# A change to a kernel

A Trainium2 kernel in Tile for eight cores. Each change is traced through the code before it is run; then its result is given, and at the end why.

## The inputs

From the reference program:

~~~python
D_MODEL = 1024
BATCH = 1
SEQ = 256
DEPTH = 1
HEAD_DIM = 64
N_FOX_HEADS = D_MODEL // 128
N_DIFF_HEADS = D_MODEL // 256
DIFF_V_DIM = 2 * HEAD_DIM
FOX_WIDTH = N_FOX_HEADS * HEAD_DIM
DIFF_QK_WIDTH = N_DIFF_HEADS * 2 * HEAD_DIM
DIFF_WIDTH = N_DIFF_HEADS * DIFF_V_DIM
MIX_WIDTH = FOX_WIDTH + DIFF_WIDTH
FOX_Q0 = 0
FOX_K0 = FOX_Q0 + FOX_WIDTH
FOX_V0 = FOX_K0 + FOX_WIDTH
FOX_F0 = FOX_V0 + FOX_WIDTH
DIFF_Q0 = FOX_F0 + N_FOX_HEADS
DIFF_K0 = DIFF_Q0 + DIFF_QK_WIDTH
DIFF_V0 = DIFF_K0 + DIFF_QK_WIDTH
IN_WIDTH = DIFF_V0 + DIFF_WIDTH
BLOCK_Q = 128
NUM_BUCKETS = 32
MAX_DISTANCE = 128
N_EXPERTS = 32
TOP_K = 4
D_FF = D_MODEL
SWIGLU_ALPHA = 1.702
SWIGLU_LIMIT = 7.0
MOE_BLOCK = 256
PLE_DIM = 256
NORM_EPS = 1e-6
NEG_INF = -1e30
kernel_name = 'hybrid_fox_diffattn_moe_ple'
_drawn_inputs = setup_float32
def setup_float32(seed: int = 0) -> dict:
    key = jax.random.key(0)
    ks = jax.random.split(key, 26)
    f32 = jnp.float32
    nrm = lambda k, shape, s: jax.random.normal(k, shape, f32) * s
    gain = lambda k, shape: 1.0 + 0.02 * jax.random.normal(k, shape, f32)
    return {
        'x': nrm(ks[0], (BATCH, SEQ, D_MODEL), 1.0),
        'p': nrm(ks[1], (DEPTH, BATCH, SEQ, PLE_DIM), 1.0),
        'rel_bias': nrm(ks[2], (NUM_BUCKETS, N_DIFF_HEADS), 0.3),
        'g_attn': gain(ks[3], (DEPTH, D_MODEL)),
        'w_in': nrm(ks[4], (DEPTH, D_MODEL, IN_WIDTH), D_MODEL ** -0.5),
        'b_f': 3.0 + 0.5 * jax.random.normal(ks[5], (DEPTH, N_FOX_HEADS), f32),
        'g_fox_q': gain(ks[6], (DEPTH, HEAD_DIM)),
        'g_fox_k': gain(ks[7], (DEPTH, HEAD_DIM)),
        'g_diff_q': gain(ks[8], (DEPTH, HEAD_DIM)),
        'g_diff_k': gain(ks[9], (DEPTH, HEAD_DIM)),
        'lambda_q1': nrm(ks[10], (DEPTH, HEAD_DIM), 0.1),
        'lambda_k1': nrm(ks[11], (DEPTH, HEAD_DIM), 0.1),
        'lambda_q2': nrm(ks[12], (DEPTH, HEAD_DIM), 0.1),
        'lambda_k2': nrm(ks[13], (DEPTH, HEAD_DIM), 0.1),
        'g_subln': gain(ks[14], (DEPTH, DIFF_V_DIM)),
        'w_out': nrm(ks[15], (DEPTH, MIX_WIDTH, D_MODEL), MIX_WIDTH ** -0.5),
        'g_mlp': gain(ks[16], (DEPTH, D_MODEL)),
        'w_router': nrm(ks[17], (DEPTH, D_MODEL, N_EXPERTS), D_MODEL ** -0.5),
        'b_router': nrm(ks[18], (DEPTH, N_EXPERTS), 0.01),
        'w1': nrm(ks[19], (DEPTH, N_EXPERTS, D_MODEL, 2 * D_FF), D_MODEL ** -0.5),
        'b1': nrm(ks[20], (DEPTH, N_EXPERTS, 2 * D_FF), 0.01),
        'w2': nrm(ks[21], (DEPTH, N_EXPERTS, D_FF, D_MODEL), D_FF ** -0.5),
        'b2': nrm(ks[22], (DEPTH, N_EXPERTS, D_MODEL), 0.01),
        'g_ple': gain(ks[23], (DEPTH, D_MODEL)),
        'w_ple_gate': nrm(ks[24], (DEPTH, D_MODEL, D_MODEL), D_MODEL ** -0.5),
        'w_ple_proj': nrm(ks[25], (DEPTH, PLE_DIM, D_MODEL), PLE_DIM ** -0.5),
    }
def setup_float32(seed=0):
    import zlib
    import numpy as np
    out = dict(_drawn_inputs(seed))
    spreads = {}
    factors = {'g_fox_q': 5.014,
     'g_fox_k': 5.149,
     'lambda_q1': 6.816,
     'g_subln': 2.746,
     'b1': 8.0,
     'b2': 8.0,
     'g_ple': 200.0,
     'b_router': 2.892}
    for name, (base, spread) in spreads.items():
        noise = np.random.default_rng([zlib.crc32(name.encode()), seed]).standard_normal(out[name].shape)
        drawn = base * np.exp(spread * noise) if base else spread * noise
        out[name] = __import__('jax').numpy.asarray(drawn.astype(out[name].dtype))
    for name, factor in factors.items():
        out[name] = (out[name] * factor).astype(out[name].dtype)
    return out
def setup_inputs():
    return {k: jnp.asarray(v).astype(jnp.bfloat16) for k, v in setup_float32(0).items()}
~~~

## The kernel

This version passes the check below. Parts that the changes do not touch are left out, as marked.

~~~python
import math
import ml_dtypes
import numpy as np
import concourse.bass as bass
from concourse import mybir
BF = mybir.dt.bfloat16
F32 = mybir.dt.float32
I32 = mybir.dt.int32
ACT = mybir.ActivationFunctionType
ALU = mybir.AluOpType
AX = mybir.AxisListType
EX = ("core_a", "core_b", "hbm")
# ... lines 13 to 15 left out
W_BUFS = 14
# ... lines 17 to 33 left out
def _consts():
    i = np.arange(128)
    ident = np.eye(128)
    anti = np.eye(128)[::-1]
    mask = np.where(i[None, :] <= i[:, None], 0.0, NEG)
    su = (i[:, None] < i[None, :]).astype(np.float64)
    ones = np.ones((128, 128))
    iota = np.tile(np.arange(256)[None, :], (128, 1)).astype(np.float64)
    si = np.zeros((128, 2, 32))
# ... lines 43 to 59 left out
def kernel(tc, ins, outs):
    nc = tc.nc
    V, A, T, G, SP = nc.vector, nc.scalar, nc.tensor, nc.gpsimd, nc.sync
    PSUM = bass.MemoryType.PSUM
    out = outs[0]
    x, p_in, w_in = ins["x"][0], ins["p"][0, 0], ins["w_in"][0]
    w_out, w_rt = ins["w_out"][0], ins["w_router"][0]
    w1, b1, w2, b2 = ins["w1"][0], ins["b1"][0], ins["w2"][0], ins["b2"][0]
# ... lines 68 to 71 left out
    sp_pid = SP.partition_id()
    g_pid = G.partition_id()
# ... lines 74 to 76 left out
    A.preload_act_table_set("natural_log_exp_and_others")
    import contextlib
    st = contextlib.ExitStack()
    with st:
        cst = st.enter_context(tc.sbuf_pool(name="cst", bufs=1))
        wst = st.enter_context(tc.sbuf_pool(name="wst", bufs=W_BUFS))
        dr = st.enter_context(tc.tile_pool(name="dr", bufs=1, space=bass.MemoryType.DRAM))
        st.enter_context(tc.manual_schedule())
# ... lines 85 to 91 stand in the diff
        onesf = cst.tile([128, 128], F32, name="onesf")
        VT = cst.tile([128, 32], F32, name="VT")
        b1g = cst.tile([128, 32], F32, name="b1g")
        b1l = cst.tile([128, 32], F32, name="b1l")
        b2s = cst.tile([4, 1024], BF, name="b2s")
        pp = cst.tile([128, 256], F32, name="pp")
        br_t = cst.tile([128, 32], BF, name="br_t")
        epst = cst.tile([128, 1], F32, name="epst")
        wpj = cst.tile([128, 2, 1024], BF, name="wpj")
        p_sb = cst.tile([32, 256], BF, name="p_sb")
        ident = ck[:, 0:128]
        anti = ck[:, 128:256]
        maskc = ck[:, 256:384]
        su = ck[:, 384:512]
        ones = ck[:, 512:640]
        iota = ck[:, 640:896]
        si = ck[:, 896:960].rearrange("p (a o) -> p a o", a=2)
        blk = ck[:, 960:1088]
        oh = ck[0:33, 1088:1472]
        def rsqrt(dst, src, tmp, scale):
            A.activation(tmp, src, ACT.Ln, bias=epst[:], scale=scale)
            A.activation(dst, tmp, ACT.Exp, scale=-0.5)
        with tc.sbuf_pool(name="at", bufs=1) as at:
            wi = at.tile([128, 8, 577], BF, name="wi")
# ... lines 116 to 119 left out
            VR = at.tile([32, 128], BF, name="VR")
            rel = at.tile([33, 1], BF, name="rel")
            bf_t = at.tile([128, 1], BF, name="bf_t")
# ... lines 123 to 127 left out
            UO = at.tile([128, 256], F32, name="UO")
            V.memset(zz[:], 0.0)
            V.memset(rel[32:33, :], 1.0)
            V.memset(VR[:], 1.25)
            V.memset(epst[:], EPS)
            V.memset(onesf[:], 1.0)
            V.memset(UO[:, 128:256], 1.0)
            bd = at.tile([128, 128], BF, name="bd")
            V.memset(bd[:], 0.0)
            for i in range(2):
                V.memset(bd[i * 64:(i + 1) * 64, i * 64:(i + 1) * 64], 1.0)
            for a in range(2):
                V.memset(pk[a][:, 97:98], 0.0)
# ... lines 141 to 146 stand in the diff
            G.dma_start(out=bf_t[:], in_=ins["b_f"][0, bass.ds(g_pid, 1)].partition_broadcast(128))
            for i, nm in enumerate(("lambda_q1", "lambda_k1", "lambda_q2", "lambda_k2")):
                G.dma_start(out=lams[:, i, :], in_=ins[nm][:, :])
            G.dma_start(out=VR[20:21, 64:128], in_=ins["g_subln"][:, bass.ds((g_pid % 2) * 64, 64)])
            G.dma_start(out=VR[21:22, :], in_=ins["g_mlp"][:, bass.ds(g_pid * 128, 128)])
            for a in range(2):
                SP.dma_start(out=x_sb[:, a, :], in_=x[a * 128:(a + 1) * 128, :])
# ... lines 154 to 158 left out
                (320, 64, sp_pid * 64 + 512),
                (384, 64, sp_pid * 64 + 1024),
                (448, 64, sp_pid * 64 + 2568),
                (512, 64, sp_d * 128 + 2632 - sp_h * 64),
# ... lines 163 to 176 stand in the diff
                s1 = w1[e].rearrange("(k p) n -> p k n", p=128)
                for j in range(4):
                    t = wst.tile([128, 2, 2048], BF, name="wt")
                    for i in range(2):
                        stream.append(SP.dma_start(out=t[:, i, :], in_=s1[:, 2 * j + i, :]))
                    w1t[e, j] = t
                s2 = w2[e].rearrange("(k p) n -> p k n", p=128)
                for j in range(2):
                    t = wst.tile([128, 4, 1024], BF, name="wt")
# ... lines 186 to 199 stand in the diff
            junk = at.tile([128, 1024], BF, name="junk")
            lnt = at.tile([128, 2], F32, name="lnt")
            rx = at.tile([128, 2], F32, name="rx")
            erow = at.tile([1, 256], BF, name="erow")
# ... lines 204 to 206 left out
            xh = at.tile([128, 8, 256], BF, name="xh")
            xl = at.tile([128, 8, 256], BF, name="xl")
# ... lines 209 to 213 left out
            bff = at.tile([128, 1], F32, name="bff")
            sq = [at.tile([128, 256], BF, name=f"sq{c}") for c in range(3)]
            rr = [at.tile([128, 256], F32, name=f"rr{c}") for c in range(3)]
            lf = at.tile([128, 2], F32, name="lf")
            fa = at.tile([128, 2], F32, name="fa")
            fqT = at.tile([65, 256], F32, name="fqT")
            fkT = at.tile([65, 256], F32, name="fkT")
            dqT = at.tile([128, 256], F32, name="dqT")
            dkT = at.tile([128, 256], F32, name="dkT")
            lamn = at.tile([128, 1], F32, name="lamn")
            gqf = at.tile([128, 1], F32, name="gqf")
            gqd = at.tile([128, 1], F32, name="gqd")
# ... lines 226 to 229 left out
            nm = [at.tile([128, 3], F32, name=f"nm{a}") for a in range(2)]
# ... lines 231 to 237 left out
            with tc.tile_pool(name="ps1", bufs=1, space=PSUM) as ps1, \
                    tc.collective(replica_groups=GROUPS, shared_outs=[MX[0][:], MX[1][:]], sems=2) as cc:
# ... lines 240 to 243 left out
                PT = [bank() for _ in range(3)]
# ... lines 245 to 259 left out
                for k in range(8):
                    if k % 2:
                        V.tensor_scalar(xh[:, k, :], xt[1][:, k // 2, :], ga[:, k:k + 1], None, op0=ALU.mult)
                    else:
                        A.activation(xh[:, k, :], xt[0][:, k // 2, :], ACT.Copy, scale=ga[:, k:k + 1])
                V.tensor_copy(rbrow[:], rbp)
                V.tensor_copy(xoc[:], x_sb[:, :, bass.ds(v_pid * 128, 128)])
                for k in range(8):
                    V.scalar_tensor_tensor(xl[:, k, :], xt[k % 2][:, k // 2, :], ga[:, k:k + 1], xh[:, k, :], op0=ALU.mult, op1=ALU.subtract)
                V.memset(fqT[64:65, :], 1.0)
                G.dma_start(out=rb_d[:], in_=rbrow[:])
                G.dma_start(out=H[:], in_=_hankel(rb_d[:]))
                G.dma_start(out=wr_b[:], in_=w_rt[:, :])
                G.dma_start(out=BR[:], in_=b1.rearrange("e (f n) -> (e f) n", n=256))
                G.dma_start(out=br_t[:], in_=ins["b_router"][0].partition_broadcast(128))
                G.dma_start(out=b2s[:], in_=b2[:, :])
                pv_ = p_in.rearrange("(a s t) d -> s a t d", a=2, s=8)
                for a in range(2):
                    G.dma_start(out=p_sb[a * 16:(a + 1) * 16, :], in_=pv_[bass.ds(g_pid, 1), a].rearrange("s t d -> (s t) d"))
# ... lines 279 to 289 stand in the diff
                def fproj(a):
                    for k in range(8):
                        T.matmul(tiny[:, 400 + a:401 + a], xh[:, k, a * 128:(a + 1) * 128], wi[:, k, 576:577], start=k == 0, stop=k == 7)
                def norm(c):
                    A.activation(sq[c][:], PT[c][:, 0:256], ACT.Square)
                    T.matmul(PT[c][:, 256:512], bd[:], sq[c][:], start=True, stop=False)
# ... lines 296 to 327 stand in the diff
                    sl = slice(a * 128, (a + 1) * 128)
                    for j in range(2):
                        js = slice(j * 64, (j + 1) * 64)
                        SS[a][j] = s = bank()[:, 0:ke]
                        T.matmul(s, dqT[js, sl], dkT[js, 0:ke], start=True, stop=False)
                        T.matmul(s, anti, H[:, 256 - ke:256], start=False, stop=True)
                def sfox(a):
                    ke = 128 * (a + 1)
                    sl = slice(a * 128, (a + 1) * 128)
                    SS[a][2] = s = bank()[:, 0:ke]
                    T.matmul(s, fqT[:, sl], fkT[:, 0:ke], start=True, stop=False)
                    T.matmul(s[:, sl], ident, maskc, start=False, stop=True)
                def soft(a, i):
                    V.tensor_reduce(nm[a][:, i:i + 1], SS[a][i], axis=AX.X, op=ALU.max, negate=True)
                    A.activation(E[a][:, i, :], SS[a][i], ACT.Exp, bias=nm[a][:, i:i + 1], accum_out=sm[a][:, i:i + 1])
                def comb(a):
                    V.reciprocal(rs[a][:, 0:2], sm[a][:, 0:2])
                    V.scalar_tensor_tensor(rs[a][:, 3:4], rs[a][:, 1:2], lamn[:], sm[a][:, 0:1], op0=ALU.mult, op1=ALU.mult)
                    V.scalar_tensor_tensor(E[a][:, 0, :], E[a][:, 1, :], rs[a][:, 3:4], E[a][:, 0, :], op0=ALU.mult, op1=ALU.add)
                def ptr(a, i):
                    t = bank()[:].bitcast(BF)[:, 0:128 * (a + 1)].rearrange("p (b t) -> p b t", b=a + 1)
                    for b in range(a + 1):
                        T.transpose(t[:, b, :], E[a][:, (2, 0)[i], b * 128:(b + 1) * 128], ident)
                    (V.tensor_copy if i else A.copy)(eT[a][i][:], t)
                op = [None, None]
                def pv(a, i):
                    if op[a] is None:
                        op[a] = bank()
                    cs = (slice(0, 64), slice(64, 192))[i]
                    for b in range(a + 1):
                        T.matmul(op[a][:, cs], eT[a][i][:, b, :], v_sb[b][:, cs], start=b == 0, stop=b == a)
                def subln(a):
                    A.activation(oj[:], op[a][:, 64:192], ACT.Square, scale=rs[a][:, 0:1], accum_out=so[a][:, 0:1])
                    rsqrt(so[a][:, 2:3], so[a][:, 0:1], so[a][:, 1:2], 1.0 / 128)
                    V.tensor_scalar(mix[a][:, 64:128], op[a][:, 64:128], rs[a][:, 0:1], so[a][:, 2:3], op0=ALU.mult, op1=ALU.mult)
                def send(a):
                    V.reciprocal(rs[a][:, 2:3], sm[a][:, 2:3])
                    V.tensor_scalar(mix[a][:, 0:64], op[a][:, 0:64], rs[a][:, 2:3], None, op0=ALU.mult)
                    mp = bank()[:, 0:128]
                    T.transpose(mp, mix[a][:], identf[:])
                    A.activation(mixT[a][:, 0, :], mp, ACT.Copy, scale=gm[:])
# ... lines 369 to 390 stand in the diff
                V.scalar_tensor_tensor(ls[:, 0:1], ls[:, 3:4], -0.2, ls[:, 2:3], op0=ALU.add, op1=ALU.subtract)
                T.matmul(tiny[:, 4:5], onesf[0:1, :], ls[:, 0:1], start=True, stop=True)
                soft(0, 2)
                V.tensor_copy(lamn[:], tiny[:, 4:5])
                comb(0)
                soft(1, 2)
                comb(1)
                for a in range(2):
                    A.activation(v_sb[a][:], pb[a][:, 0:192], ACT.Copy, scale=rx[:, a:a + 1])
                xop = tiny[:, 64:192].bitcast(BF)
                for a in range(2):
                    T.transpose(xop[:, a * 128:(a + 1) * 128], xoc[:, a, :], ident)
# ... lines 403 to 406 left out
                V.tensor_scalar(gm[:], VT[:, 20:21], 0.8, None, op0=ALU.mult)
# ... lines 408 to 421 left out
                cc.wait_inc(cc.sems[0], inc0, acquire=[MX[0][:]])
                cc.wait_inc(cc.sems[1], inc1, acquire=[MX[1][:]])
            with tc.tile_pool(name="ps3", bufs=1, space=PSUM) as ps3, \
                    tc.collective(replica_groups=GROUPS, shared_outs=[PK[0][:], PK[1][:]], sems=2) as cc:
                incs = []
                for a in range(2):
# ... lines 428 to 435 left out
                    hT = at.tile([128, 128], F32, name="hT", bufs=2)
                    V.scalar_tensor_tensor(hT[:], ht[:], VT[:, 21:22], xo[:, a * 128:(a + 1) * 128], op0=ALU.mult, op1=ALU.add)
                    ho = at.tile([128, 128], F32, name="ho", bufs=2)
                    hj = at.tile([128, 128], F32, name="hj", bufs=2)
                    V.tensor_tensor(ho[:], hp[:], xoc[:, a, :], op=ALU.add)
                    lp_ = ps3.tile([128, 32], F32, name="lp_", bufs=2)
                    T.matmul(lp_[:], hT[:], wr_f[:], start=True, stop=True)
                    A.activation(hj[:], ho[:], ACT.Square, accum_out=pk[a][:, 96:97])
                    A.activation(pk[a][:, 0:64].bitcast(BF), ho[:], ACT.Copy)
                    V.tensor_copy(pk[a][:, 64:96], lp_[:])
                    incs.append(cc.remote_dma_broadcast_einops(PK[a][:], pk[a][:], remote_sem=cc.sems[a], repeat="R p f -> S p R f"))
                for dst, o in ((b1g, 0), (b1l, 1)):
                    bps = ps3.tile([128, 32], BF, name="bps", bufs=1)
                    T.transpose(bps[:], BR[:, o::2], ident[0:32, 0:32])
                    V.tensor_scalar(dst[:], bps[:], float(o), None, op0=ALU.add)
                for a in range(2):
                    cc.wait_inc(cc.sems[a], incs[a], acquire=[PK[a][:]])
# ... lines 453 to 473 stand in the diff
            po = ps4.tile([128, 2, 4], F32, name="po")
            cnp = ps4.tile([1, 4], F32, name="cnp")
            l32, m8, nm1, lr, ex, gs = [[mo.tile([128, n], F32, name=f"{nm}{a}") for a in range(2)] for nm, n in
                                        (("l32", 32), ("m8", 8), ("nm1", 1), ("lr", 32), ("ex", 32), ("gs", 2))]
            pm = mo.tile([128, 2, 4], F32, name="pm")
            for a in range(2):
                V.tensor_reduce(lg[:, a, :], PK[a][:, :, 64:97].rearrange("p r e -> p e r"), axis=AX.X, op=ALU.add)
            rsqrt(rt[:], lg[:, :, 32:33].rearrange("p a o -> p (a o)"), rt1[:], 1.0 / 1024)
            for a in range(2):
                V.scalar_tensor_tensor(l32[a][:], lg[:, a, 0:32], rt[:, a:a + 1], br_t[:], op0=ALU.mult, op1=ALU.add)
# ... lines 484 to 491 left out
            for a in range(2):
                A.activation(xm[:, a], PK[a][:, :, 0:64].bitcast(BF), ACT.Copy, scale=rt[:, a:a + 1])
            T.matmul(cnp[:], ones[:, 0:1], mkl[:, 0, :], start=True, stop=False)
            T.matmul(cnp[:], ones[:, 0:1], mkl[:, 1, :], start=False, stop=True)
            T.matmul(po[:, 0, :], su, mkl[:, 0, :], start=True, stop=True)
            T.matmul(po[:, 1, :], ones, mkl[:, 0, :], start=True, stop=False)
# ... lines 498 to 507 stand in the diff
            for a in range(2):
                for e in range(4):
# ... lines 510 to 529 stand in the diff
            rA = regs(A, mybir.EngineType.Activation)
            for k in range(8):
                gp = ps4.tile([128, 4, 128], F32, name="gp", bufs=4)
                for a in range(2):
                    T.matmul(gp[:].shape_from_register(rT[7]), xm[:, a, k, :], Sel[:, a, :, 0:128].shape_from_register(rT[8]), start=a == 0, stop=a == 1)
                if k % 2:
                    V.tensor_scalar(xgT[:, k, :, 0:128].shape_from_register(rV[8]), gp[:].shape_from_register(rV[7]), VT[:, k:k + 1], None, op0=ALU.mult)
                else:
                    A.activation(xgT[:, k, :, 0:128].shape_from_register(rA[8]), gp[:].shape_from_register(rA[7]), ACT.Copy, scale=VT[:, k:k + 1])
            for k in range(8):
                gp = ps4.tile([128, 4, 128], F32, name="gp", bufs=4)
                for a in range(2):
                    T.matmul(gp[:].shape_from_register(rT[4]), xm[:, a, k, :], Sel[:, a, :, 128:256].shape_from_register(rT[5]), start=a == 0, stop=a == 1)
                if k % 2:
                    V.tensor_scalar(xgT[:, k, :, 128:256].shape_from_register(rV[5]), gp[:].shape_from_register(rV[4]), VT[:, k:k + 1], None, op0=ALU.mult)
                else:
                    A.activation(xgT[:, k, :, 128:256].shape_from_register(rA[5]), gp[:].shape_from_register(rA[4]), ACT.Copy, scale=VT[:, k:k + 1])
            for a in range(2):
                V.tensor_scalar(nm1[a][:], m8[a][:, 0:1], -1.0, None, op0=ALU.mult)
                V.tensor_scalar(mk[:, a, :], lr[a][:], -3.2e38, None, op0=ALU.is_lt)
                A.activation(ex[a][:], l32[a][:], ACT.Exp, bias=nm1[a][:])
            A.preload_act_table_set("sigmoid_and_others")
            for a in range(2):
                V.scalar_tensor_tensor(ex[a][:], ex[a][:], 1.0, mk[:, a, :], op0=ALU.mult, op1=ALU.mult, accum_out=gs[a][:, 0:1])
# ... lines 554 to 567 stand in the diff
                return ps5.tile([128, 512], F32, name="po2", bufs=2)
            def unit(e, f):
                pg = ps5.tile([128, 512], F32, name="pgl", bufs=2)[:].rearrange("p (o n) -> p o n", o=2)
                for o in range(2):
                    for k in range(8):
                        T.matmul(pg[:, o, :].shape_from_register(rT[e]), w1t[e, k // 2][:, k % 2, 256 * f + o:256 * f + 256:2],
# ... lines 574 to 633 stand in the diff
                    T.transpose(ptp[:, k, :], p_sb[:, k * 128:(k + 1) * 128], ident[0:32, 0:32])
                V.tensor_copy(pT[:], ptp)
                ppp = scratch()[:, 0:256]
                for g in range(4):
# ... lines 638 to 663 stand in the diff
            h2T = [ps6.tile([128, 4, 32], F32, name=f"h2T{c}") for c in range(2)]
            hnT = mo.tile([128, 8, 32], BF, name="hnT")
            zp = ps6.tile([128, 256], F32, name="zp")
            def tsum(c):
                for i in range(4):
                    j = 4 * c + i
# ... lines 670 to 683 stand in the diff
                        T.matmul(zp[g * 32:(g + 1) * 32, :], hnT[:, k, :], Wg[k // 4][:, k % 4, g * 256:(g + 1) * 256], start=k == 0, stop=k == 7, tile_position=(0, g * 32))
            for c in range(2):
                tsum(c)
                rsum(2 * c)
                rsum(2 * c + 1)
            sj = mo.tile([128, 256], F32, name="sj")
            s2 = mo.tile([128, 3], F32, name="s2")
            nh = mo.tile([128, 1], F32, name="nh")
            V.memset(nh[:], -0.5)
            A.activation(sj[:], h2p[:], ACT.Square, accum_out=s2[:, 0:1])
# ... lines 694 to 697 left out
            V.tensor_scalar(s2[:, 1:2], ssp[:], 1.0 / 1024, EPS, op0=ALU.mult, op1=ALU.add)
            G.tensor_tensor(s2[:, 2:3], s2[:, 1:2], nh[:], op=ALU.pow)
            zs = mo.tile([128, 256], F32, name="zs")
            A.activation(zs[:], zp[:], ACT.Sigmoid, scale=s2[:, 2:3])
            V.tensor_tensor(zs[:], zs[:], pp[:], op=ALU.mult)
            V.tensor_tensor(fin[:], h2p[:], zs[:], op=ALU.add)
            inc = cc.remote_dma_broadcast_einops(FIN, fin[:], remote_sem=cc.sems[0], repeat="R (g o) c -> S o R g c", sizes={"g": 4, "o": 32})
            cc.wait_inc(cc.sems[0], inc, acquire=[FIN])
        ov = out[0].rearrange("(a r t) d -> a t r d", a=2, r=8)
        SP.dma_start(out=ov[0], in_=FIN[0:16].rearrange("p r g c -> p r (g c)"))
        A.dma_start(out=ov[1], in_=FIN[16:32].rearrange("p r g c -> p r (g c)"))
def _hankel(src):
    return bass.AP(src.tensor, src.offset, [[1, 128], [1, 256]])
~~~

## The check

Each version is built for the chip and then run in the instruction-level simulator with its race detector on. The run must end, and the outputs must be finite and agree with the reference within bounds. A version can fail by a data race, a semaphore race, a deadlock, NaN or inf, wrong values, a read of memory that it has not written, or a refusal by the build. The simulator fills memory that was never written with NaN and refuses most reads of bytes that still belong to an earlier tile. Tile gives a tile its slot at its first write; tiles of one tag take their slots in the order in which the code first writes them, while other ready work may be reordered; a deadlock over slots is found when the kernel is built.

## Change 1, to the kernel above

~~~diff
--- before.py
+++ after.py
@@ -85,7 +85,7 @@
         ck = cst.tile([128, CW], BF, name="ck")
         x_sb = cst.tile([128, 2, 1024], BF, name="x_sb")
         PK = [cst.tile([128, 8, 98], F32, name=f"PK{a}") for a in range(2)]
-        RS = [cst.tile([128, 2, 512], BF, name=f"RS{c}") for c in range(2)]
+        RS = [cst.tile([128, 1024], BF, name=f"RS{a}") for a in range(2)]
         own = cst.tile([128, 2, 32], BF, name="own")
         identf = cst.tile([128, 128], F32, name="identf")
         blkf = cst.tile([128, 128], F32, name="blkf")
@@ -141,6 +141,11 @@
             A.dma_start(out=ck[:, 0:128], in_=pack_d[:, 0:128])
             A.dma_start(out=VA[:], in_=ins["g_attn"][0].rearrange("(k p) -> k p", p=128))
             A.dma_start(out=ck[:, 128:], in_=pack_d[:, 128:])
+            for r, nm in ((16, "g_diff_q"), (17, "g_diff_k"), (18, "g_fox_q"), (19, "g_fox_k")):
+                for h in range(2):
+                    A.dma_start(out=VR[r:r + 1, h * 64:(h + 1) * 64], in_=ins[nm][:, :])
+            A.dma_start(out=VR[0:8, :], in_=ins["g_mlp"][0].rearrange("(k p) -> k p", p=128))
+            A.dma_start(out=VR[8:16, :], in_=ins["g_ple"][0].rearrange("(k p) -> k p", p=128))
             wsrc = w_in.rearrange("(k p) n -> p k n", p=128)
             G.dma_start(out=rel[0:32, :], in_=ins["rel_bias"][:, bass.ds(g_d, 1)])
             G.dma_start(out=wi[:, :, 576:577], in_=wsrc[:, :, bass.ds(g_pid + 1536, 1)])
@@ -163,14 +168,8 @@
             ]
             for o, wd, off in cols:
                 SP.dma_start(out=wi[:, :, o:o + wd], in_=wsrc[:, :, bass.ds(off, wd)])
-            for r, nm in ((16, "g_diff_q"), (17, "g_diff_k"), (18, "g_fox_q"), (19, "g_fox_k")):
-                for h in range(2):
-                    SP.dma_start(out=VR[r:r + 1, h * 64:(h + 1) * 64], in_=ins[nm][:, :])
-            SP.dma_start(out=VR[0:8, :], in_=ins["g_mlp"][0].rearrange("(k p) -> k p", p=128))
-            SP.dma_start(out=VR[8:16, :], in_=ins["g_ple"][0].rearrange("(k p) -> k p", p=128))
             for hf in range(2):
                 SP.dma_start(out=wo[hf * 64:(hf + 1) * 64, :, :], in_=w_out[hf * 512:(hf + 1) * 512, :].rearrange("(r i) n -> i r n", i=64))
-            SP.dma_start(out=wpj[:], in_=ins["w_ple_proj"][0].rearrange("(k p) n -> p k n", p=128))
             stream = []
             w1t, w2t = {}, {}
             for e in range(4):
@@ -186,14 +185,15 @@
                     for i in range(0, 4, 2):
                         stream.append(SP.dma_start(out=t[:, i:i + 2, :], in_=s2[:, 4 * j + i:4 * j + i + 2, :]))
                     w2t[e, j] = t
+            stream.append(SP.dma_start(out=wpj[:], in_=ins["w_ple_proj"][0].rearrange("(k p) n -> p k n", p=128)))
             Wg = []
             for j in range(2):
                 t = wst.tile([128, 4, 1024], BF, name="wt")
                 for i in range(0, 4, 2):
                     stream.append(SP.dma_start(out=t[:, i:i + 2, :], in_=ins["w_ple_gate"][0].rearrange("(k p) n -> p k n", p=128)[:, 4 * j + i:4 * j + i + 2, :]))
                 Wg.append(t)
-            for i in range(2, len(stream)):
-                tc.add_manual_dep(stream[i].ins, stream[i - (2 if i < 2 * W_BUFS else 3)].ins.name,
+            for i in range(3, len(stream)):
+                tc.add_manual_dep(stream[i].ins, stream[i - 3].ins.name,
                                   mybir.DependencyInfo(mybir.DependencyClass.Sync, mybir.DependencyReason.DATA),
                                   reason="throttle")
             ss = at.tile([128, 2], F32, name="ss")
@@ -279,11 +279,9 @@
                 G.dma_start(out=own[:], in_=own_d[bass.ds(g_pid, 1), :, :].rearrange("o p f -> (o p) f").rearrange("p (a f) -> p a f", a=2))
                 for a in range(2):
                     A.activation(junk[:], x_sb[:, a, :], ACT.Square, accum_out=ss[:, a:a + 1])
-                def chunk(c):
-                    xs = (xh, xl)
-                    for i, xx in enumerate(xs):
-                        for k in range(8):
-                            T.matmul(PT[c][:, 0:256], wi[:, k, c * 128:(c + 1) * 128], xx[:, k, :], start=k == 0 and i == 0, stop=k == 7 and i == len(xs) - 1)
+                def chunk(c, i):
+                    for k in range(8):
+                        T.matmul(PT[c][:, 0:256], wi[:, k, c * 128:(c + 1) * 128], (xh, xl)[i][:, k, :], start=k == 0 and i == 0, stop=k == 7 and i == 1)
                 def vproj(a):
                     for k in range(8):
                         T.matmul(pb[a][:, 0:192], xh[:, k, a * 128:(a + 1) * 128], wi[:, k, 384:576], start=k == 0, stop=k == 7)
@@ -296,32 +294,35 @@
                     T.matmul(PT[c][:, 256:512], ones[0:1, :], erow[:], start=False, stop=True)
                     A.activation(rr[c][:], PT[c][:, 256:512], ACT.Ln, scale=1.0 / 64)
                     A.activation(rr[c][:], rr[c][:], ACT.Exp, scale=-0.5)
-                chunk(0)
+                chunk(0, 0)
+                chunk(0, 1)
                 for a in range(2):
                     T.transpose(tiny[0:1, 64 + a * 128:192 + a * 128], ss[:, a:a + 1], identf[:])
                 V.tensor_scalar(erow[:], tiny[0:1, 64:320], 64 * EPS / 1024, 64 * EPS * EPS, op0=ALU.mult, op1=ALU.add)
-                chunk(1)
-                norm(0)
-                for a in range(2):
-                    fproj(a)
+                rsqrt(rx[:], ss[:], lnt[:], 1.0 / 1024)
+                chunk(1, 0)
                 vps = tiny[:, 8:24].bitcast(BF)
                 T.transpose(vps, VR[:], ident[0:32, 0:32])
-                norm(1)
-                rsqrt(rx[:], ss[:], lnt[:], 1.0 / 1024)
-                V.tensor_copy(bff[:], bf_t[:])
                 V.tensor_copy(VT[:], vps)
                 V.scalar_tensor_tensor(gqd[:], VT[:, 16:17], 0.125, VT[:, 17:18], op0=ALU.mult, op1=ALU.mult)
                 V.scalar_tensor_tensor(gqf[:], VT[:, 18:19], 0.125, VT[:, 19:20], op0=ALU.mult, op1=ALU.mult)
-                V.scalar_tensor_tensor(dqT[:], PT[0][:, 0:256], gqd[:], rr[0][:], op0=ALU.mult, op1=ALU.mult)
-                V.tensor_tensor(dkT[:], PT[1][:, 0:256], rr[1][:], op=ALU.mult)
-                chunk(2)
+                chunk(1, 1)
+                norm(0)
+                for a in range(2):
+                    fproj(a)
+                V.tensor_copy(bff[:], bf_t[:])
                 for a in range(2):
                     V.tensor_scalar(fl[:, a:a + 1], tiny[:, 400 + a:401 + a], rx[:, a:a + 1], bff[:], op0=ALU.mult, op1=ALU.add)
                 V.scalar_tensor_tensor(fa[:], fl[:], -1.0, fl[:], op0=ALU.mult, op1=ALU.min)
+                V.scalar_tensor_tensor(dqT[:], PT[0][:, 0:256], gqd[:], rr[0][:], op0=ALU.mult, op1=ALU.mult)
+                chunk(2, 0)
+                norm(1)
                 A.activation(fa[:], fa[:], ACT.Exp)
                 A.activation(fa[:], fa[:], ACT.Ln, bias=1.0)
+                V.tensor_tensor(UO[:, 0:128], su, ident, op=ALU.add)
                 V.scalar_tensor_tensor(lf[:], fl[:], 0.0, fa[:], op0=ALU.min, op1=ALU.subtract)
-                V.tensor_tensor(UO[:, 0:128], su, ident, op=ALU.add)
+                V.tensor_tensor(dkT[:], PT[1][:, 0:256], rr[1][:], op=ALU.mult)
+                chunk(2, 1)
                 SS = [[None] * 3 for _ in range(2)]
                 def sdiff(a):
                     ke = 128 * (a + 1)
@@ -369,22 +370,22 @@
                     V.scalar_tensor_tensor(mixT[a][:, 1, :], mp, gm[:], mixT[a][:, 0, :], op0=ALU.mult, op1=ALU.subtract)
                     return cc.remote_dma_broadcast_einops(MX[a][:], mixT[a][:], remote_sem=cc.sems[a], repeat="R p a f -> S p R a f")
                 norm(2)
-                sdiff(0)
-                sdiff(1)
-                for a in range(2):
-                    vproj(a)
                 cps = bank()[0:1, 0:256]
                 T.matmul(cps, lf[:, 0:1], UO[:], start=True, stop=False)
                 T.matmul(cps[:, 128:256], lf[:, 1:2], UO[:, 0:128], start=False, stop=True)
+                V.tensor_scalar(fkT[64:65, :], cps, -1.0, None, op0=ALU.mult)
+                sdiff(0)
+                sdiff(1)
+                V.scalar_tensor_tensor(fqT[0:64, :], PT[2][0:64, 0:256], gqf[0:64, :], rr[2][0:64, :], op0=ALU.mult, op1=ALU.mult)
+                V.tensor_tensor(fkT[0:64, :], PT[2][64:128, 0:256], rr[2][64:128, :], op=ALU.mult)
                 soft(0, 0)
                 soft(0, 1)
-                V.tensor_scalar(fkT[64:65, :], cps, -1.0, None, op0=ALU.mult)
-                V.scalar_tensor_tensor(fqT[0:64, :], PT[2][0:64, 0:256], gqf[0:64, :], rr[2][0:64, :], op0=ALU.mult, op1=ALU.mult)
-                V.tensor_tensor(fkT[0:64, :], PT[2][64:128, 0:256], rr[2][64:128, :], op=ALU.mult)
+                soft(1, 0)
+                soft(1, 1)
                 sfox(0)
                 sfox(1)
-                soft(1, 0)
-                soft(1, 1)
+                for a in range(2):
+                    vproj(a)
                 V.tensor_tensor(lp[:], lams[:, 0::2, :], lams[:, 1::2, :], op=ALU.mult)
                 V.tensor_reduce(ls[:, 0:2], lp[:], axis=AX.X, op=ALU.add)
                 A.activation(ls[:, 2:4], ls[:, 0:2], ACT.Exp)
@@ -453,21 +454,22 @@
         mo = st.enter_context(tc.sbuf_pool(name="mo", bufs=1))
         xm = mo.tile([128, 2, 8, 128], BF, name="xm")
         Sel = mo.tile([128, 2, 4, 256], BF, name="Sel")
-        GST = mo.tile([128, 4, 2, 256], BF, name="GST")
+        GST = mo.tile([128, 4, 3, 256], BF, name="GST")
         xgT = mo.tile([128, 8, 4, 256], BF, name="xgT")
         FIN = xgT[0:32]
         mk = mo.tile([128, 2, 32], BF, name="mk")
         mkl = mo.tile([128, 2, 4], BF, name="mkl")
         gl = mo.tile([128, 2, 4], F32, name="gl")
         glb = mo.tile([128, 2, 4], BF, name="glb")
-        gsl = mo.tile([128, 4, 2], F32, name="gsl")
-        cn = mo.tile([1, 2], F32, name="cn")
-        ci = mo.tile([1, 7], I32, name="ci")
+        gsl = mo.tile([128, 4, 3], F32, name="gsl")
+        cn = mo.tile([1, 3], F32, name="cn")
+        ci = mo.tile([1, 8], I32, name="ci")
         swi = [[mo.tile([128, 4, 256], BF, name=f"{n}_{b}") for n in "gls"] for b in range(2)]
         for b in range(2):
             for t in swi[b]:
                 G.memset(t[:], 0.0)
         lg = mo.tile([128, 2, 33], F32, name="lg")
+        G.memset(gsl[:], 0.0)
         rt = mo.tile([128, 2], F32, name="rt")
         rt1 = mo.tile([128, 2], F32, name="rt1")
         with tc.tile_pool(name="ps4", bufs=1, space=PSUM) as ps4:
@@ -498,10 +500,11 @@
             T.matmul(po[:, 1, :], su, mkl[:, 1, :], start=False, stop=True)
             V.tensor_reduce(cn[:, 0:1], cnp[:], axis=AX.X, op=ALU.max)
             V.tensor_scalar(ci[:, 0:4], cnp[:], 1.0, None, op0=ALU.max)
-            V.tensor_scalar(cn[:, 1:2], cn[:, 0:1], -128.0, 512.0, op0=ALU.add, op1=ALU.mult)
+            V.tensor_scalar(cn[:, 1:2], cn[:, 0:1], -192.0, 512.0, op0=ALU.add, op1=ALU.mult)
+            V.tensor_scalar(cn[:, 2:3], cn[:, 0:1], -64.0, 512.0, op0=ALU.add, op1=ALU.mult)
             V.tensor_scalar(ci[:, 4:5], cn[:, 0:1], 1.0, 128.0, op0=ALU.max, op1=ALU.min)
             V.tensor_scalar(ci[:, 5:6], cn[:, 0:1], -128.0, 1.0, op0=ALU.add, op1=ALU.max)
-            V.tensor_scalar(ci[:, 6:7], cn[:, 1:2], 1.0, 512.0, op0=ALU.max, op1=ALU.min)
+            V.tensor_scalar(ci[:, 6:8], cn[:, 1:3], 1.0, 512.0, op0=ALU.max, op1=ALU.min)
             for a in range(2):
                 V.scalar_tensor_tensor(pm[:, a, :], mkl[:, a, :], -1000.0, po[:, a, :], op0=ALU.mult, op1=ALU.add)
             V.tensor_scalar(pm[:], pm[:], 1000.0, None, op0=ALU.add)
@@ -510,20 +513,20 @@
                     V.tensor_scalar(Sel[:, a, e, :], iota, pm[:, a, e:e + 1], None, op0=ALU.is_equal)
             def regs(eng, et):
                 _, vs = nc.values_load_multi_w_load_instructions(
-                    ci[0:1, 0:7], engines=[et], min_val=1, max_val=512,
+                    ci[0:1, 0:8], engines=[et], min_val=1, max_val=512,
                     skip_runtime_bounds_check_because="clamped above: counts lie in 1..256 and widths in 1..512")
                 pats = [[(1, vs[e])] for e in range(4)]
                 pats += [[(1, vs[5]), (128, 4)], [(1, vs[5]), (256, 4)], [(1, vs[6])]]
-                pats += [[(1, vs[4]), (128, 4)], [(1, vs[4]), (256, 4)]]
+                pats += [[(1, vs[4]), (128, 4)], [(1, vs[4]), (256, 4)], [(1, vs[7])]]
                 if eng is not T:
                     pats += [[(1, vs[e]), (256, 4)] for e in range(4)]
                 rr = [eng.shape_register(i) for i in range(len(pats))]
-                order = [7, 8, 4, 5, 0, 1, 2, 3, 6] + list(range(9, len(pats)))
+                order = [7, 8, 4, 5, 0, 1, 2, 3, 6, 9] + list(range(10, len(pats)))
                 for i in range(0, len(order), 4):
                     eng.move_shape([rr[n] for n in order[i:i + 4]], [pats[n] for n in order[i:i + 4]])
                 return rr
             wu2 = ps4.tile([128, 512], F32, name="wu2")
-            for _ in range(7):
+            for _ in range(5):
                 T.matmul(wu2[:], ident, xm[:, 0, 0:4, :], start=True, stop=True)
             rT = regs(T, mybir.EngineType.PE)
             rV = regs(V, mybir.EngineType.DVE)
@@ -554,14 +557,12 @@
                 V.reciprocal(gs[a][:, 1:2], gs[a][:, 0:1])
                 V.tensor_scalar(gl[:, a, :], ex[a][:, bass.ds(v_pid * 4, 4)], gs[a][:, 1:2], None, op0=ALU.mult)
             V.tensor_copy(glb[:], gl[:])
-        ysend = [mo.tile([128, 2, 512], BF, name=f"ysend{c}") for c in range(2)]
         fin = mo.tile([128, 256], BF, name="fin")
         hb = [mo.tile([128, 8, 256], BF, name=f"hb{i}") for i in range(2)]
-        oes = [mo.tile([128, 2, 1024], BF, name=f"oe{i}") for i in range(2)]
+        oes = [mo.tile([128, 5, 512], BF, name=f"oe{i}") for i in range(2)]
         glT = mo.tile([4, 2, 128], BF, name="glT")
+        ysend = [oes[0][:, 2 * a:2 * a + 2, :].rearrange("p c n -> p (c n)") for a in range(2)]
         pT = mo.tile([128, 2, 32], BF, name="pT")
-        for i in range(2):
-            G.memset(oes[i][:, 1, :], 0.0)
         with tc.tile_pool(name="ps5", bufs=1, space=PSUM) as ps5,                 tc.collective(replica_groups=GROUPS, shared_outs=[RS[0][:], RS[1][:]], sems=2) as cc:
             y = [[ps5.tile([128, 512], F32, name=f"y{a}{c}") for c in range(2)] for a in range(2)]
             def scratch():
@@ -574,60 +575,69 @@
                                  xgT[:, k, e, :].shape_from_register(rT[e]), start=k == 0, stop=k == 7)
                 g_, l_, s_ = swi[f // 4]
                 i, c = f % 4, e * 8 + f
+                A.activation(l_[:, i, :].shape_from_register(rA[e]), pg[:, 1, :].shape_from_register(rA[e]), ACT.Identity, bias=b1l[:, c:c + 1])
                 V.tensor_scalar(g_[:, i, :].shape_from_register(rV[e]), pg[:, 0, :].shape_from_register(rV[e]), b1g[:, c:c + 1], 7.0, op0=ALU.add, op1=ALU.min)
                 if i == 3:
-                    A.activation(s_[:].shape_from_register(rA[9 + e]), g_[:].shape_from_register(rA[9 + e]), ACT.Sigmoid, scale=1.702)
-                V.tensor_scalar(l_[:, i, :].shape_from_register(rV[e]), pg[:, 1, :].shape_from_register(rV[e]), b1l[:, c:c + 1], 8.0, op0=ALU.add, op1=ALU.min)
+                    A.activation(s_[:].shape_from_register(rA[10 + e]), g_[:].shape_from_register(rA[10 + e]), ACT.Sigmoid, scale=1.702)
                 if i == 3:
                     hs = slice(f - 3, f + 1)
-                    lo, hi = slice(0, 128), slice(128, 256)
-                    V.tensor_scalar(l_[:].shape_from_register(rV[9 + e]), l_[:].shape_from_register(rV[9 + e]), -6.0, None, op0=ALU.max)
-                    for w in (lo, hi):
-                        V.tensor_tensor(l_[:, :, w], l_[:, :, w], g_[:, :, w], op=ALU.mult)
-                    for w in (lo, hi):
-                        V.tensor_tensor(hb[e % 2][:, hs, w], l_[:, :, w], s_[:, :, w], op=ALU.mult)
+                    V.tensor_scalar(l_[:].shape_from_register(rV[10 + e]), l_[:].shape_from_register(rV[10 + e]), 8.0, -6.0, op0=ALU.min, op1=ALU.max)
+                    V.tensor_tensor(l_[:], l_[:], g_[:], op=ALU.mult)
+                    V.tensor_tensor(hb[e % 2][:, hs, :], l_[:], s_[:], op=ALU.mult)
             def second(e):
                 oe, hbT = oes[e % 2], hb[e % 2]
-                ps = [scratch() for _ in range(2)]
-                for j in range(2):
+                po_ = scratch()
+                for f in range(8):
                     for c in range(2):
-                        for f in range(4 * j, 4 * j + 4):
-                            T.matmul(ps[c][:], hbT[:, f, 0:128], w2t[e, j][:, f % 4, c * 512:(c + 1) * 512], start=f == 0, stop=f == 7)
-                A.activation(oe[:, 0, 0:512], ps[0][:], ACT.Copy, scale=gsl[:, e, 0:1])
-                V.tensor_scalar(oe[:, 0, 512:1024], ps[1][:], gsl[:, e, 0:1], None, op0=ALU.mult)
+                        T.matmul(po_[c * 64:(c + 1) * 64, :], hbT[:, f, 0:64], w2t[e, f // 4][:, f % 4, c * 512:(c + 1) * 512],
+                                 start=f == 0, stop=f == 7, tile_position=(0, c * 64))
+                A.activation(oe[:, 0, 0:256], po_[:, 0:256], ACT.Copy, scale=gsl[:, e, 0:1])
+                V.tensor_scalar(oe[:, 0, 256:512], po_[:, 256:512], gsl[:, e, 0:1], None, op0=ALU.mult)
+                n = 0
+                for w, r, o in ((1, 9, 64), (2, 6, 128)):
+                    for c in range(2):
+                        pc_ = scratch() if n % 2 else ps5.tile([128, 512], F32, name="pgl", bufs=2)
+                        n += 1
+                        for f in range(8):
+                            T.matmul(pc_[:].shape_from_register(rT[r]), hbT[:, f, o:o + 128],
+                                     w2t[e, f // 4][:, f % 4, c * 512:(c + 1) * 512].shape_from_register(rT[r]), start=f == 0, stop=f == 7)
+                        A.activation(oe[:, 2 * w - 1 + c, :].shape_from_register(rA[r]), pc_[:].shape_from_register(rA[r]), ACT.Copy, scale=gsl[:, e, w:w + 1])
+                for a in range(2):
+                    ta = slice(a * 128, (a + 1) * 128)
+                    for c in range(2):
+                        h = slice(c * 64, (c + 1) * 64)
+                        T.matmul(y[a][c][:], GST[h, e, 0, ta], oe[h, 0, :], start=e == 0, stop=False)
+                    for w, r in ((1, 9), (2, 6)):
+                        for c in range(2):
+                            T.matmul(y[a][c][:].shape_from_register(rT[r]), GST[:, e, w, ta], oe[:, 2 * w - 1 + c, :].shape_from_register(rT[r]),
+                                     start=False, stop=e == 3 and w == 2)
+            def setup(e):
+                t = scratch()
+                gt = t[:].bitcast(BF)[:, 0:768].rearrange("p (w t) -> p w t", w=3)
+                gq = t[:, 400:403]
+                for a in range(2):
+                    ta = slice(a * 128, (a + 1) * 128)
+                    for c in range(2):
+                        T.transpose(gt[c * 64:(c + 1) * 64, 0, ta], Sel[:, a, e, 0:64], ident, **({"tile_position": (0, 64)} if c else {}))
+                    for w, o in ((1, 64), (2, 128)):
+                        T.transpose(gt[:, w, ta], Sel[:, a, e, o:o + 128], ident)
                 for c in range(2):
-                    p2 = ps5.tile([128, 512], F32, name="pgl", bufs=2)
-                    for f in range(8):
-                        T.matmul(p2[:].shape_from_register(rT[6]), hbT[:, f, 128:256],
-                                 w2t[e, f // 4][:, f % 4, c * 512:(c + 1) * 512].shape_from_register(rT[6]), start=f == 0, stop=f == 7)
-                    A.activation(oe[:, 1, c * 512:(c + 1) * 512].shape_from_register(rA[6]), p2[:].shape_from_register(rA[6]), ACT.Copy, scale=gsl[:, e, 1:2])
-                for c in range(2):
-                    cs = slice(c * 512, (c + 1) * 512)
                     for a in range(2):
-                        T.matmul(y[a][c][:], GST[:, e, 0, a * 128:(a + 1) * 128], oe[:, 0, cs], start=False, stop=False)
+                        T.matmul(gq[c * 64:(c + 1) * 64, 0:1], Sel[:, a, e, 0:64], glb[:, a, e:e + 1], start=a == 0, stop=a == 1, tile_position=(0, c * 64))
+                for w, o in ((1, 64), (2, 128)):
                     for a in range(2):
-                        T.matmul(y[a][c][:].shape_from_register(rT[6]), GST[:, e, 1, a * 128:(a + 1) * 128], oe[:, 1, cs].shape_from_register(rT[6]),
-                                 start=False, stop=e == 3)
-            def setup():
-                for e in range(4):
-                    gt = scratch()[:].bitcast(BF)[:, 0:512].rearrange("p (w t) -> p w t", w=2)
-                    for w in range(2):
-                        for a in range(2):
-                            T.transpose(gt[:, w, a * 128:(a + 1) * 128], Sel[:, a, e, w * 128:(w + 1) * 128], ident)
-                    (A.copy if e % 2 else V.tensor_copy)(GST[:, e], gt)
-                gq = scratch()
-                for e in range(4):
-                    for w in range(2):
-                        for a in range(2):
-                            T.matmul(gq[:, e * 2 + w:e * 2 + w + 1], Sel[:, a, e, w * 128:(w + 1) * 128], glb[:, a, e:e + 1], start=a == 0, stop=a == 1)
-                V.tensor_copy(gsl[:].rearrange("p e w -> p (e w)"), gq[:, 0:8])
+                        T.matmul(gq[:, w:w + 1], Sel[:, a, e, o:o + 128], glb[:, a, e:e + 1], start=a == 0, stop=a == 1)
+                A.copy(GST[:, e], gt)
+                V.tensor_copy(gsl[:, e, 0:2], gq[:, 0:2])
+                V.tensor_copy(gsl[64:128, e, 2:3], gq[64:128, 2:3])
+            def bias2():
                 glp = scratch()[0:4, 0:256].rearrange("p (a t) -> p a t", a=2)
                 for a in range(2):
                     T.transpose(glp[:, a, :], gl[:, a, :], identf[:])
                 V.tensor_copy(glT[:], glp)
                 for a in range(2):
                     for c in range(2):
-                        T.matmul(y[a][c][:], glT[:, a, :], b2s[:, c * 512:(c + 1) * 512], start=True, stop=False)
+                        T.matmul(y[a][c][:], glT[:, a, :], b2s[:, c * 512:(c + 1) * 512], start=False, stop=False)
             def ple():
                 ptp = scratch()[:].bitcast(BF)[:, 0:64].rearrange("p (k t) -> p k t", k=2)
                 for k in range(2):
@@ -638,26 +648,22 @@
                     for k in range(2):
                         T.matmul(ppp[g * 32:(g + 1) * 32, :], pT[:, k, :], wpj[:, k, g * 256:(g + 1) * 256], start=k == 0, stop=k == 1, tile_position=(0, g * 32))
                 V.tensor_copy(pp[:], ppp)
-            for f in range(8):
-                unit(0, f)
-            setup()
             for e in range(4):
-                if e == 1:
-                    unit(e + 1, 0)
-                    unit(e + 1, 1)
+                for f in range(8):
+                    unit(e, f)
+                    if f == 5:
+                        setup(e)
+                if e == 3:
+                    bias2()
                 second(e)
-                if e == 2:
-                    ple()
-                if e < 3:
-                    for f in range(2 if e == 1 else 0, 8):
-                        unit(e + 1, f)
             incs = []
-            for c in range(2):
-                V.tensor_copy(ysend[c][:, 0, :], y[0][c][:])
-                A.copy(ysend[c][:, 1, :], y[1][c][:])
-                incs.append(cc.remote_dma_broadcast_einops(RS[c][:], ysend[c][:], remote_sem=cc.sems[c], rearrange="R (S t) a d -> S (R t) a d"))
-            for c in range(2):
-                cc.wait_inc(cc.sems[c], incs[c], acquire=[RS[c][:]])
+            for a in range(2):
+                V.tensor_copy(ysend[a][:, 0:512], y[a][0][:])
+                A.copy(ysend[a][:, 512:1024], y[a][1][:])
+                incs.append(cc.remote_dma_broadcast_einops(RS[a][:], ysend[a], remote_sem=cc.sems[a], rearrange="R (S t) d -> S (R t) d"))
+            ple()
+            for a in range(2):
+                cc.wait_inc(cc.sems[a], incs[a], acquire=[RS[a][:]])
         with tc.tile_pool(name="ps6", bufs=1, space=PSUM) as ps6, \
                 tc.collective(replica_groups=GROUPS, shared_outs=[FIN], sems=1) as cc:
             h2p = ps6.tile([128, 256], F32, name="h2p")
@@ -670,14 +676,14 @@
                     for a in range(2):
                         T.matmul(h2T[c][:, i, :], PK[a][:, j, 0:64].bitcast(BF), own[:, a, :], start=a == 0, stop=False)
                     for a in range(2):
-                        T.matmul(h2T[c][:, i, :], RS[c][:, a, i * 128:(i + 1) * 128], si[:, a, :], start=False, stop=a == 1)
+                        T.matmul(h2T[c][:, i, :], RS[a][:, j * 128:(j + 1) * 128], si[:, a, :], start=False, stop=a == 1)
                 V.tensor_tensor(hnT[:, 4 * c:4 * c + 4, :], h2T[c][:], VT[:, 8 + 4 * c:12 + 4 * c].unsqueeze(2).to_broadcast([128, 4, 32]), op=ALU.mult)
             def rsum(g):
                 gs_ = slice(g * 32, (g + 1) * 32)
                 for a in range(2):
                     T.matmul(h2p[gs_, :], own[:, a, :], PK[a][:, 2 * g:2 * g + 2, 0:64].bitcast(BF), start=a == 0, stop=False, tile_position=(0, g * 32))
                 for a in range(2):
-                    T.matmul(h2p[gs_, :], si[:, a, :], RS[g // 2][:, a, (g % 2) * 256:(g % 2) * 256 + 256], start=False, stop=a == 1, tile_position=(0, g * 32))
+                    T.matmul(h2p[gs_, :], si[:, a, :], RS[a][:, g * 256:(g + 1) * 256], start=False, stop=a == 1, tile_position=(0, g * 32))
             def gate(c):
                 for k in range(4 * c, 4 * c + 4):
                     for g in range(4):
~~~

### Trace

1. Hunks in order.
 - `RS` becomes two `[128, 1024]` tiles, indexed by token half instead of column half.
 - Ten VR row loads move from SP to the Activation queue.
 - `wpj` joins `stream` after the w2 loads; throttle distance is 3 throughout.
 - `chunk(c, i)` is split; projections, norms, `cps`, softmaxes and `vproj` are reordered (banks PT, tiny, pb, `bank()`).
 - `GST` has 3 windows, `gsl` 3, `cn` 3, `ci` 8; `gsl` is zeroed.
 - Width register 9 is new; the per-expert registers move to 10..13; warm-up drops to 5 matmuls.
 - `oes` becomes `[128, 5, 512]`, `ysend` aliases `oes[0]`, and the oe memsets go.
 - `unit`, `second`, `setup(e)`, `bias2` and the driver loop are rewritten (tags po2, pgl).
 - Sends go per half, `ple` follows them, and ps6 reads `RS[a]`.

2. VR. `V.memset(VR[:], 1.25)` stands above the moved loads, so Tile's write-after-write edge covers them. Rows 0-7, 8-15 and 16-19 come from Activation, 20 and 21 from GpSimd: disjoint. Does the earlier `T.transpose(vps, VR[:], ...)` outrun them? It has read-after-write edges on all of them, and none of those DMAs waits on TensorE. No cycle.

3. Stream. Tag "wt" gets 6 tiles per expert, 24, then 2 for Wg; 14 slots. Tile 14 (e=2, w1 j=2) needs tile 0, freed by unit(0); tile 23 needs tile 9, freed by unit(1). `wpj` sits behind tile 23, and its only printed reader, `ple`, comes after second(3). Wg tiles 24 and 25 need w2t[1]'s slots, freed by second(1). Consumption order equals load order, so SP never waits on something behind it.

4. Written bits in the projections. `chunk(1,0)`, the vps transpose, `chunk(1,1)`: the transpose clears bits in tiny, not in PT[1], so the PT[1] group continues with i=1, start=False. Similarly `chunk(2,0)`, norm(1), `chunk(2,1)`: norm(1) starts in PT[1], a different tile and so a different bank. norm(0) comes after both halves of chunk 0. In tiny, each fproj(a) group is 8 consecutive matmuls; a=1's start clears bits, and column 400's data stays.

5. Producers before moved reads. `erow` precedes norm(0). `rx` from `rsqrt(rx[:], ss[:], ...)` precedes `fl`. `VT`, `gqd`, `gqf` precede dqT. `lf` and `UO` precede `cps`. `fkT[64:65]` and both lower halves precede sfox. dqT and dkT precede sdiff, and pb is written by vproj before `v_sb`. Each name has its writer earlier.

6. Could the new `bank()` order deadlock? Definitions at lines 240-243 are left out. Sequence: PT0-2, cps, four sdiff tiles, two sfox tiles. Reusing PT2 needs VectorE's fqT and fkT, which need norm(2) and the earlier cps read, not sdiff. Reusing an sdiff slot for sfox needs soft, which stands before sfox on VectorE and ScalarE and needs only sdiff. No back edge appears in the printed lines.

7. Registers. For T, pats has 4+3+3 = 10 entries; r=6 is vs[6], r=9 is vs[7]. `order` lists 0..9 once, moved in groups 4, 4, 2. Others have 14, and `rV[10 + e]`, `rA[10 + e]` hit vs[e] with (256, 4). Width for max count 50: (50-64)*512 clamps to 1; for 65: 512; for 192 in ci[6]: 0 to 1; for 193: 512. Whether 14 shape registers fit, the Trainium skill does not say; 13 were already used.

8. Windows. w=0 covers slots 0-63 (duplicated on both partition halves), w=1 64-191, w=2 128-255. Is 128-191 counted twice? `V.tensor_copy(gsl[64:128, e, 2:3], ...)` leaves rows 0-63 of window 2 at the memset zero, so those slots contribute 0 there. The product needs finite hb: swi is zeroed once, and stale columns are only multiplied by g (at most 7 above, finite), so zero times finite is zero.

9. setup's bank. gt uses 768 bf16 = fp32 columns 0-383; gq is 400-402. Transposes come first; each gq pair (a=0 start, a=1 add) is adjacent, so a later start clears only bits of finished columns, as the Trainium skill's PSUM page describes. Column 0 is written on partitions 0-63 and 64-127 by c=0,1. All 128 rows of gt are written before `A.copy(GST[:, e], gt)`. ScalarE and VectorE both read this bank; Tile serialises two engines on one bank.

10. second. po_: groups c=0 and c=1 interleave over f in one bank, but on quadrants 0-1 and 2-3; zero regions are per quadrant, so neither start clears the other. Does y mix row tiles? `GST[h, e, 0, ta]` with h=64:128 writes y[a][1], h=0:64 writes y[a][0]: different banks. The following 128-row matmuls share those array rows, and the y[a][1] pair has the form of sdiff's j=1 row-half matmul followed by `anti`.

11. y bits. At e=0 the w=0 matmul starts each bank over all 512 columns; all later ones, bias2 included, use start=False on set bits. Width-1 windows add only to column 0.

12. oe without memset: is an unwritten byte read? The evacuation writes width rA[r], the y matmul reads width rT[r], both loaded from the same ci. Slot 0 is written whole by two 256-column halves. Nothing unwritten is read.

13. po2 and pgl: y takes 4 banks, each tag 2, total 8. second takes po2, pgl, po2, pgl, po2, each drained by engines that do not wait on later tiles. In unit, VectorE waits behind ScalarE on pg; acyclic.

14. ysend: second(2) is the last reader of oes[0]; second(3) uses oes[1]. Tile's write-after-read edge orders the copies. Slots 0-1 and 2-3 are disjoint, and `ple` does not touch oes while the sends read it.

15. Exchange. `"R (S t) d -> S (R t) d"` puts 16 rows from each of 8 senders on partitions (R t); tsum reads columns j*128, rsum g*256, both over a with si[:, a]. This matches the old layout with c folded into the columns. xgT is overwritten through FIN only after peers hold this core's RS, so after its units.

16. Space: GST +2048, oes +2048, ysend -4096; small tiles grow 16+4+4 bytes. The old total cannot be formed exactly because of left-out lines, but growth is at most tens of bytes per partition. Operands: GpSimd touches no PSUM here, and the narrow tiles are in SBUF.

17. Weighing: no step ended in a fault. The riskiest new access is the register-width read of oe without memset, closed by the matching rA[r]/rT[r] widths; next are the 64-column packed tiles, closed by quadrant-wise zero regions. Residual doubt lies in left-out bank definitions and builder limits. The forecast is a pass.

Verdict before the run: it passes the check (chance of passing: 77 in 100).

### Result

The version passed the check.

## Why change 1 passed

A near version read memory that it had not written, or went out of bounds:

~~~text
concourse.bass_interp.WorkerFailure: Worker process crashed during simulation: 1 (exit code 1), 2 (exit code 1), 3 (exit code 1), 4 (exit code 1), 5 (exit code 1), 6 (exit code 1), 7 (exit code 1), 8 (exit code 1)
Worker 1 raised RuntimeError: Attempt to read data for sbuf tensor gsl_741 (id: 135) accessed memory that's potentially conflicting with
- xh_282 (line 207, id: 76)
(The other workers' errors are in this exception's `raised`, and on stderr.)
~~~

From that version to this one:

~~~diff
--- before.py
+++ after.py
@@ -470,4 +470,5 @@
                 G.memset(t[:], 0.0)
         lg = mo.tile([128, 2, 33], F32, name="lg")
+        G.memset(gsl[:], 0.0)
         rt = mo.tile([128, 2], F32, name="rt")
         rt1 = mo.tile([128, 2], F32, name="rt1")
~~~

The easiest place to break is the third column of `gsl`. `setup(e)` fills columns 0 and 1 on all 128 rows with `V.tensor_copy(gsl[:, e, 0:2], gq[:, 0:2])`, but column 2 only on the upper half, `gsl[64:128, e, 2:3]`. Rows 0-63 must stay zero, because slots 128-191 already belong to the window at 64. Yet `second(e)` scales by `gsl[:, e, w:w + 1]`, which at w=2 reads all 128 rows, even when `rA[6]` has width 1. `G.memset(gsl[:], 0.0)` supplies the 64 missing rows, and it stands before every `setup`, so Tile orders the later copies after it.

The near version lacks exactly that line. Its message names a read of `gsl_741` that conflicts with `xh_282`, a tile of the closed `at` pool: the unwritten rows still belonged to `xh`. The reading instruction is not named; likely it is the w=2 `A.activation` of expert 0. The rule, that bytes still belonging to an earlier tile may not be read, comes from the check and the message. On a chip, stale `xh` bytes as gates would likely give wrong sums for an expert whose count passes 128, in the first of each 512 columns only while the largest count is at most 192 (`rT[6]` has width 1) and in all of them beyond that, or NaN; not run.

The trace in hindsight. The forecast was right. Step 8 decided it: it saw that the partial copy leaves rows 0-63 of window 2 "at the memset zero", which is the line the near version lacks. Step 17 ranks the `oe` read as riskiest instead; the near run shows that `gsl` is the place that breaks. The recounts hold: 10 patterns for TensorE and 14 for the others, 26 `wt` tiles on 14 slots, 8 PSUM banks, and +2048 +2048 -4096 bytes. Step 6 rested on the left-out `bank()` lines, step 7 on an unstated limit for shape registers, and step 16 on a total that could not be formed. The pass settles all three for the build and the simulator only.

To carry over. When a change fills only some partitions of a tile's column but a later instruction reads that column on all 128 as a scale, check that a full write, such as a memset, precedes it; a narrower output width does not narrow the scale read.
